# A change to a kernel

A Trainium2 kernel in raw Bass. Each change is traced through the code before it is run; then its result is given, and at the end why.

## The inputs

From the reference program:

~~~python
D_MODEL = 1024
BATCH = 1
SEQ = 256
DEPTH = 2
N_A_LAYERS = DEPTH // 2
N_B_LAYERS = DEPTH - N_A_LAYERS
CHUNK = 128
A_EXPAND = 2
A_WIDTH = A_EXPAND * D_MODEL
A_GROUPS = 16
A_GROUP_DIM = A_WIDTH // A_GROUPS
HEAD_DIM = 64
N_Q_HEADS = D_MODEL // HEAD_DIM
N_KV_HEADS = max(1, N_Q_HEADS // 8)
Q_PER_KV = N_Q_HEADS // N_KV_HEADS
B_WIDTH = N_Q_HEADS * HEAD_DIM
KV_WIDTH = N_KV_HEADS * HEAD_DIM
WINDOW = 128
ROPE_THETA = 10000.0
EPS = 1e-5
N_MIXERS = 2
N_RET_LAYERS = (DEPTH + 1) // 2
N_MLA_LAYERS = DEPTH // 2
DN_ALPHA = (2.0 * DEPTH) ** 0.25
DN_BETA = (8.0 * DEPTH) ** -0.25
LN_EPS = 1e-5
ROPE_BASE = 10000.0
RET_HEADS = 4
RET_DK = D_MODEL // RET_HEADS
RET_DV = 2 * RET_DK
RET_HK = RET_HEADS * RET_DK
RET_HV = RET_HEADS * RET_DV
RET_IN = 2 * RET_HK + 2 * RET_HV
RET_CHUNK = 128
MLA_HEADS = 8
MLA_NOPE = 128
MLA_ROPE = 64
MLA_VDIM = 128
MLA_Q_RANK = 384
MLA_KV_RANK = 256
MLA_IN = MLA_Q_RANK + MLA_KV_RANK + MLA_ROPE
MLA_QBLOCK = 128
PEER_HEADS = 8
def setup_inputs(seed=0):
    out = dict(first_inputs(seed))
    for name, value in second_inputs(seed + 1).items():
        if name != "x":
            out[name + "_2"] = value
    return out
def setup_inputs(seed=0):
    import zlib
    import numpy as np
    out = dict(_drawn_inputs(seed))
    spreads = {}
    factors = {'a_norm_g': 5.345,
     'a_ln_g': 8.0,
     'a_ln_b': 8.0,
     'a_bs': 8.0,
     'kv_norm_g': 8.0,
     'b_kv': 4.573,
     'b_norm_g': 8.0,
     'b_bq': 8.0,
     'b_sinks': 3.894,
     'ret_gn_g_2': 8.0,
     'ret_gn_b_2': 8.0,
     'mla_q_norm_2': 8.0,
     'mla_kv_norm_2': 8.0,
     'peer_u_2': 2.94}
    for name, (base, spread) in spreads.items():
        noise = np.random.default_rng([zlib.crc32(name.encode()), seed]).standard_normal(out[name].shape)
        drawn = base * np.exp(spread * noise) if base else spread * noise
        out[name] = __import__('jax').numpy.asarray(drawn.astype(out[name].dtype))
    for name, factor in factors.items():
        out[name] = (out[name] * factor).astype(out[name].dtype)
    return out
~~~

## The kernel

This version passes the check below. Parts that the changes do not touch are left out, as marked.

~~~python
from contextlib import ExitStack
import numpy as np
import concourse.bass as bass
from concourse import mybir
P = 128
T = 256
NB = T // P
D = 1024
DC = D // P
W_A = 2048
RING = 2
SPLIT = 4
GATED = 23
SPAN = 39
MERGED = 3
# ... lines 16 to 20 left out
HEADS_B, KVH, DH = 16, 2, 64
RET_H, RET_DK, RET_DV = 4, 256, 512
MLA_H, Q_RANK, KV_RANK, ROPE = 8, 384, 256, 64
# ... lines 24 to 64 left out
def first_index(stages):
    at, out = 0, {}
# ... lines 67 to 70 left out
SLAB0, N_SLABS = first_index(SLAB_STAGES)
X0, _ = first_index(X_STAGES)
SLABS = dict(SLAB_STAGES)
XTILES = dict(X_STAGES)
# ... lines 75 to 84 left out
def tiles_before(slab):
    return sum(1 for name, count in SLAB_STAGES for n in range(count)
               if gives_tile(name, n) and SLAB0[name] + n < slab and (SLAB0[name] + n) % 4 == slab % 4)
# ... lines 88 to 94 left out
def build(nc, h_kept, slabs, x_in, cols_in, rows_in, ws_in, keys_in, pos_row, pos_col, rope_in, diff_in, out):
    f32, u32, i32 = mybir.dt.float32, mybir.dt.uint32, mybir.dt.int32
    f32r = mybir.dt.float32r
    ALU, ACT, AX = mybir.AluOpType, mybir.ActivationFunctionType, mybir.AxisListType
    ctx = ExitStack()
    with ctx:
        def sb(name, shape, dt=f32):
            return ctx.enter_context(nc.sbuf_tensor(name, shape, dt))
        made = {}
        def sem(name):
            if name not in made:
                made[name] = ctx.enter_context(nc.semaphore(name))
            return made[name]
# ... lines 108 to 129 left out
        st = sb("st", [P, 8, 6])
        mv = sb("mv", [P, 8, 2])
        rstd = sb("rstd", [P, 8])
        mx = sb("mx", [P, 32])
        negm = sb("negm", [P, 32])
        rsum = sb("rsum", [P, 32])
        esink = sb("esink", [P, 32])
        idle = sb("idle", [P, 1])
        rden = sb("rden", [P, 32])
        GG = [ctx.enter_context(nc.psum_tensor(f"GG{i}", [P, 2, 512], f32)) for i in range(2)]
        G = [GG[i // 2][:, i % 2, :] for i in range(4)]
        XX = [ctx.enter_context(nc.psum_tensor(f"XX{i}", [P, 2, 512], f32)) for i in range(2)]
        X = [XX[i // 2][:, i % 2, :] for i in range(4)]
# ... lines 143 to 154 left out
        def bc(ap, axis, n):
            shape = list(ap.shape)
# ... lines 157 to 176 left out
        B_sink = area(32000, 16)
# ... lines 178 to 183 left out
        B_qT = area(5888, DC, T)
# ... lines 185 to 213 left out
        M_c = area(0, NB, 768)
# ... lines 215 to 219 left out
        M_qn = area(4864, MLA_H, T)
        M_qr = area(6912, NB, 512)
        M_qrT = area(7936, 4, T)
# ... lines 223 to 226 left out
        M_oTh = area_r("M_oTh", 21248, DC, T)
# ... lines 228 to 253 left out
        QUERIES = SLABS["pq0"] - MERGED
# ... lines 255 to 265 left out
        half_done = sem("half_done")
        g_free = [sem(f"g_free{i}") for i in range(4)]
        x_full = sem("x_full")
        x_free = [sem(f"x_free{i}") for i in range(4)]
        dve_step, act_step, pool_step = sem("dve_step"), sem("act_step"), sem("pool_step")
# ... lines 271 to 279 left out
        def at(n, size):
            return bass.ds(n * size, size) if not isinstance(n, int) else slice(n * size, (n + 1) * size)
        def flat(ap):
            names = "abcd"[:len(ap.shape) - 1]
            return ap.rearrange(f"p {' '.join(names)} -> p ({' '.join(names)})")
# ... lines 285 to 288 left out
        def x_read(eng, stage, i=None):
            tiles = range(max(0, XTILES[stage] - 4), XTILES[stage]) if i is None else [i]
# ... lines 291 to 293 left out
        def g_tile(eng, stage, j, n):
            s = SLAB0[stage] + j
            eng.wait_ge(half_done, n * 2 + 2 * (SLAB0[stage] + 1))
            return G[s % 4], g_free[s % 4]
        def w_tile(eng, stage, g, b):
# ... lines 299 to 301 left out
            else:
                eng.wait_ge(half_done, 2 * (SLAB0[stage] + WIDE[stage] * (g + 1)))
            return G[s % 4], g_free[s % 4]
        def g_read(eng, stage):
            for n in range(max(0, SLABS[stage] - 4), SLABS[stage]):
                if gives_tile(stage, n):
                    s = SLAB0[stage] + n
                    eng.wait_ge(g_free[s % 4], tiles_before(s) + 1)
# ... lines 310 to 337 left out
        def _(pe):
# ... lines 339 to 349 left out
            def bank_free(s, r):
                before = tiles_before(s)
                if before or not isinstance(r, int) or r:
                    pe.wait_ge(g_free[s % 4], r + before)
# ... lines 354 to 368 left out
            def project_wide(stage, src, ready=None, first=0, needed=lambda p, half: 2 * p + half + 1, following=None):
# ... lines 370 to 374 left out
                for g in range(first, groups):
# ... lines 376 to 378 left out
                    for p in range(per - 2 if tail else per):
                        for half in range(2):
                            inputs_ready(g, p, half)
                            wide_half(stage, g, p, half, src, range(NB)).then_inc(half_done, 1)
                    if tail:
# ... lines 384 to 388 left out
                        for p, half in ((per - 2, 0), (per - 2, 1), (per - 1, 0)):
                            wide_half(stage, g, p, half, src, [1]).then_inc(half_done, 1)
                        wide_half(stage, g, per - 1, 1, src, [1], [0])
                        following()
                        wide_half(stage, g, per - 1, 1, src, [1], [1]).then_inc(half_done, 1)
            def lead_part(s, out, b, chunks, src, rounded, rest, first, final, between=None, transposed=None):
# ... lines 395 to 407 left out
                def rest_of_activations(half):
# ... lines 409 to 413 left out
                    if b == 1:
                        last.then_inc(half_done, 1)
# ... lines 416 to 447 left out
            def project_slab(s, r, src, k, rows, between=None):
                hi, lo = src
                bank_free(s, r)
                bank = G[s % 4]
                for half in range(2):
# ... lines 453 to 464 left out
                    last.then_inc(half_done, 1)
# ... lines 466 to 473 left out
            def project_merged(l, m):
                s0, pair = SLAB0[f"pq{l}"] + MERGED, m % 2
                s = s0 + m
                if m < 2:
                    for i in range(2):
                        pe.wait_ge(g_free[2 * pair + i], tiles_before(s0 + 2 * pair + i))
                else:
                    pe.wait_ge(*pair_taken(l, m))
                for half in range(2):
                    q = half_ready(s, 0, half)
                    parts = [(4 * half + i, a, slice(i * 256 + a * P, i * 256 + (a + 1) * P)) for i in range(4) for a in range(2)]
# ... lines 485 to 490 left out
                    last.then_inc(half_done, 1)
# ... lines 492 to 530 left out
            def release_used():
                for stage, i in used:
                    pe.wait_ge(x_full, X0[stage] + i + 1)
                    pe.sem_inc(half_done, 1)
                used.clear()
            def attention(name, scores, transposes, values, between=None):
                for kind, k in attention_order(name):
                    stage = f"{name}_{kind}{k}"
                    if kind == "t":
                        if between is not None:
                            between(k, 0)
                        pe.wait_ge(sem(f"p_{name}"), k + 1)
                    if kind == "v":
                        for u in VALUES_OF[name][k]:
                            x_read(pe, f"{name}_t{u}")
                    if kind == "k":
                        if k % 2 == 0:
                            half_ready(SLAB0["m_kv1"], 0, k // 2)
                        keys_values(4 + k, x_begin(stage, 0))
                        if k % 2:
                            half_used(stage, 0)
                        continue
                    if (kind, name) == ("s", "m") and k in (4, 6):
                        x_read(pe, f"m_k{k - 4}")
                    if (kind, name) == ("v", "m") and k >= 2:
                        x_read(pe, f"m_k{2 * k - 3}")
                    tile = x_begin(stage, 0)
                    if kind == "s":
                        last = scores(k, tile)
                    elif kind == "v":
                        last = values(k, tile)
                    else:
                        for to, src in transposes(k):
                            last = nc.tensor.transpose(tile[:, to:to + P], src, ident[:, :])
                    last.then_inc(x_full, 1)
                    if kind == "t":
                        release_used()
                        if between is not None:
                            between(k, 1)
# ... lines 570 to 604 left out
            def gate_chunk(n):
# ... lines 606 to 614 left out
                if c % 4 == 3:
                    last.then_inc(half_done, 1)
# ... lines 617 to 627 left out
            transpose_rows("b_qtr", B_q, tiles=(0, 1, 2))
            gate_chunk(0)
            gate_chunk(1)
            transpose_rows("b_qtr", B_q, tiles=(3,))
# ... lines 632 to 653 left out
            def b_values(k, tile):
                b, i = k // 2, k % 2
                for a in range(4):
                    parts = [(2 * (4 * i + a) + e, kc) for e in range(2) for kc in range(b + 1)]
# ... lines 658 to 698 left out
            def experts(l):
                lead_rows(f"pq{l}", hT, lambda i: transpose_block(f"p_tr{l}", h, f"h_mix{l}", 1, [i]), f"rounded_p_tr{l}",
                          lambda i: x_read(pe, f"p_tr{l}", i))
                def scores(i):
                    b, part = SCORES[i]
                    if part == 1:
                        s = SLAB0[f"pq{l}"] + 2
                        pe.wait_ge(g_free[s % 4], tiles_before(s) + 1)
# ... lines 707 to 745 left out
                def gates(x):
# ... lines 747 to 750 left out
                    for q in range(4):
                        to = X[gate_bank(l, x % 2)][:, q * P:(q + 1) * P]
# ... lines 753 to 770 left out
                def v_slab(j, r, first):
                    for a in range(2):
# ... lines 773 to 776 left out
                        last.then_inc(half_done, 1)
# ... lines 778 to 791 left out
                for d in range(2):
                    for j, a in ((2, 0), (2, 1), (3, 0), (3, 1)):
# ... lines 794 to 796 left out
                        elif d:
                            last.then_inc(half_done, 1)
                pe.wait_ge(x_full, y0 + 4)
                pe.sem_inc(half_done, 1)
# ... lines 801 to 902 left out
            def out_half(p, half, parts=(0, 1)):
# ... lines 904 to 910 left out
                if 1 in parts:
                    last.then_inc(half_done, 1)
# ... lines 913 to 921 left out
        def _(act):
            def row(dst, name, loaded="rows_loaded", a=0, n=None):
                n = ROWN[name] if n is None else n
                src = rows_in[0:1, ROW0[name] + a:ROW0[name] + a + n]
                act.dma_start(dst, src.broadcast_to([P, n])).then_inc(sem(loaded), 16)
# ... lines 927 to 935 left out
            def split_half(s, half, r=0):
                j = s % 2
                act.wait_ge(slab_loaded[j][half], r * 32 + 16 * (s // 2 + 1))
                n = 2 * s + half - SPLIT
                if n >= 0:
                    act.wait_ge(half_done, r * 8 + (n + 1))
                n = columns_of(s)
                nc.scalar.activation(w_hi[:, 2 * j + half, 0:n], ring[j][:, half * 1024:half * 1024 + n],
                                     ACT.Copy).then_inc(hi_ready, 1)
            def split(s, r=0):
                for half in range(2):
                    split_half(s, half, r)
# ... lines 948 to 985 left out
            def seam(stage, name, following, first=None):
# ... lines 987 to 996 left out
                if following:
                    split_half(s0, 1)
                    split_half(s0 + 1, 0)
                if first is not None:
                    first()
                if following:
                    split_half(s0 + 1, 1)
                root_block(name, 1)
            def round_T(stage, to, scale=None, tiles=4):
                for i in range(tiles):
                    tile, _ = x_tile(act, stage, i)
                    for dst, g in zip(to, scale or [None]):
                        if g is None:
                            last = nc.scalar.activation(flat(dst[:, 2 * i:2 * i + 2, :]), tile[:, :], ACT.Copy)
                            continue
                        for a in range(min(2, dst.shape[1] - 2 * i)):
# ... lines 1013 to 1022 stand in the diff
                        tile, free = g_tile(act, stage, (first + j) % 4, n)
                        nc.scalar.activation(flat(dst)[:, at(n, 512)], tile[:, :], func).then_inc(free, 1)
            def take_wide(stage, dst, blocks, then={}, done=None):
                def take(g, b):
                    tile, free = w_tile(act, stage, g, b)
                    nc.scalar.activation(dst[:, b, g * 512:(g + 1) * 512], tile[:, :], ACT.Copy
                                         ).then_inc(sem(done) if done else free, 1)
                for j in range(SLABS[stage]):
# ... lines 1031 to 1034 left out
                    if SLAB0[stage] + j + RING < N_SLABS:
                        split(SLAB0[stage] + j + RING)
                    if j in then:
                        then[j]()
                if 1 in blocks:
                    take(SLABS[stage] // 2 - 1, 1)
            def take_rows(stage, dst, every=1):
                for j, n in slabs_of(stage):
                    if j % every == 0:
# ... lines 1044 to 1050 stand in the diff
                        s, row = units[name][k]
                        act.wait_ge(sem(f"max_{name}"), k + 1)
                        n = s.shape[1]
                        if sinks:
                            nc.scalar.activation(esink[:, row:row + n], esink[:, row:row + n], ACT.Exp)
                        tile, free = x_tile(act, stage, 0)
# ... lines 1057 to 1063 stand in the diff
                        tile, free = x_tile(act, stage, 0)
                        nc.scalar.activation(probsT[name][k], tile[:, :], ACT.Copy).then_inc(free, 1)
                    elif kind == "v" and round_to is not None:
                        tile, _ = x_tile(act, stage, 0)
                        nc.scalar.activation(flat(round_to[:, 2 * k:2 * k + 2, :]), tile[:, :], ACT.Copy
                                             ).then_inc(sem(f"rounded_{name}"), 1)
                    if (kind, k) in then:
                        then[kind, k]()
            root_block("a", 0)
            split_half(0, 0)
# ... lines 1074 to 1076 left out
            split_half(0, 1)
            act.wait_ge(sem("a_scale"), 1)
            for g in range(2):
                nc.scalar.activation(xs[:, 1, g * 512:(g + 1) * 512], h[:, 1, g * 512:(g + 1) * 512], ACT.Copy,
                                     scale=rstd[:, 1:2]).then_inc(sem("xs_a"), 1)
# ... lines 1082 to 1098 left out
            def mix_weights():
                act.dma_start(flat(A_ws), ws_in).then_inc(sem("ws_loaded"), 16)
# ... lines 1101 to 1117 left out
            for i in range(8):
                s = SLAB0["a_g"] + i
                act.wait_ge(half_done, 2 * (s + 1))
                nc.scalar.activation(G[s % 4][:, :], G[s % 4][:, :], ACT.Silu).then_inc(sem("a_silu"), 1)
# ... lines 1122 to 1127 left out
            def keep_residual(b, g):
                s = wide_slab("a_out", g, b)
                act.wait_ge(sem("xs_b"), 2 * b + g + 1)
                nc.scalar.activation(h[:, b, g * 512:(g + 1) * 512], G[s % 4][:, :], ACT.Copy).then_inc(g_free[s % 4], 1)
# ... lines 1132 to 1139 left out
            split_half(SLAB0["b_q"] + RING, 0)
            round_tile("b_tr", hKV_hi, 0, "kv_g", "rounded_kv", "b_rest")
            split_half(SLAB0["b_q"] + RING, 1)
            round_tile("b_tr", hKV_hi, 1, "kv_g", "rounded_kv", "b_rest")
            split_half(SLAB0["b_q"] + 1 + RING, 0)
            round_tile("b_tr", hKV_hi, 2, "kv_g", "rounded_kv", "b_rest")
            split_half(SLAB0["b_q"] + 1 + RING, 1)
# ... lines 1147 to 1149 left out
            take_cols("b_g", B_gT, ACT.Silu, count=1)
            tile, free = x_tile(act, "b_ktr", 0)
            act.wait_ge(sem("pads_zero"), 2)
            nc.scalar.activation(flat(B_kTe)[0:64, :], tile[0:64, :], ACT.Copy)
# ... lines 1154 to 1160 stand in the diff
                    nc.scalar.activation(flat(B_gT)[:, j * 512:(j + 1) * 512], tile[:, :], ACT.Silu).then_inc(free, 1)
# ... lines 1162 to 1168 stand in the diff
                ("t", 9): last_gates})
            seam("b_out", "fin", "r_v", lambda: round_block("r_tr", hT_hi, 0))
            round_block("r_tr", hT_hi, 1)
            take_wide("r_v", R_vh, (0, 1), done="rounded_r_v")
# ... lines 1173 to 1179 left out
            for i in range(RET_H):
                act.wait_ge(sem("r_s_scaled"), i + 1)
                nc.scalar.activation(flat(R_sh[:, i, :, :]), X[(X0["r_s"] + i) % 4][:, :], ACT.Copy
                                     ).then_inc(sem("rounded_r_s"), 1)
            for i in range(8):
                tile, free = x_tile(act, "r_y", i)
                nc.scalar.activation(R_y[:, i % 2, (i // 2) * RET_DV:(i // 2 + 1) * RET_DV], tile[:, :],
                                     ACT.Copy).then_inc(free, 1)
# ... lines 1188 to 1197 left out
            def experts(l):
                round_block(f"p_tr{l}", hT_hi, 1)
                act.wait_ge(sem(f"h_mix{l}"), 2 * NB)
                act.dma_start(flat(keysT), keys_in[l]).then_inc(sem(f"keys_loaded{l}"), 16)
# ... lines 1202 to 1204 left out
                def take_query_columns():
                    for i in range(2):
                        tile, free = x_tile(act, f"p_qt{l}", i)
                        nc.scalar.activation(flat(K_q[:, 2 * i:2 * i + 2, :]), tile[:, :], ACT.Copy).then_inc(free, 1)
# ... lines 1209 to 1214 left out
                def copy_part(m):
                    act.wait_ge(half_done, 2 * (SLAB0[f"pq{l}"] + MERGED + m + 1))
                    if m:
                        act.wait_ge(sem(f"summed{l}"), m)
                    nc.scalar.activation(addend[:, :, :], parts_of(m)[1], ACT.Copy).then_inc(sem(f"part_copied{l}"), 1)
                for n in range(8):
# ... lines 1221 to 1232 left out
                    else:
                        nc.scalar.activation(flat(K_q)[:, at(n, 512)], tile[:, :], ACT.Copy).then_inc(free, 1)
# ... lines 1235 to 1269 left out
                def hot1(x):
# ... lines 1271 to 1274 left out
                    for q in range(4):
                        last = nc.scalar.activation(hot[:, x % 3, q, :], iota[:, :], ACT.Abs,
                                                    bias=picksT[:, 0, 4 * x + q:4 * x + q + 1], scale=-1.0)
                    last.then_inc(sem(f"distance{l}"), 1)
                    act.wait_ge(sem(f"distance{l}"), hot1_count(x))
                    nc.scalar.activation(hot[:, x % 3, :, :], hot[:, x % 3, :, :], ACT.Relu, bias=1.0,
                                         scale=-1.0).then_inc(sem(f"hot1_{l}"), 1)
# ... lines 1282 to 1300 left out
                for n in range(GATED + SPAN, 64):
                    if n == 63:
                        act.wait_ge(half_done, 2 * SLAB0[f"v{l}"] - 1)
                        x_read(act, f"p_w{l}")
                        for j in range(4):
                            nc.scalar.activation(hT_hi[:, j, :], big[:, at(j, T)], ACT.Copy).then_inc(sem(f"gated_hi{l}"), 1)
# ... lines 1307 to 1322 left out
            def round_latents(stage, i, chunks):
                tile, _ = x_tile(act, stage, i)
                for a, c in enumerate(chunks):
                    last = nc.scalar.activation(M_cTh[:, c, :], tile[:, a * T:(a + 1) * T], ACT.Copy, scale=col("m_kvg", c))
                last.then_inc(sem(f"rounded_{stage}"), 1)
            def latent_norm(name, r, a, z):
# ... lines 1329 to 1331 left out
                for b in range(NB):
                    nc.scalar.activation(M_cn[:, b, a:z], M_c[:, b, a:z], ACT.Copy, scale=rstd[:, r + b:r + b + 1]
                                         ).then_inc(sem(f"{name}_ready"), 1)
            def take_keys_values(stage, i, n):
                tile, free = x_tile(act, stage, i)
                if n % 2 == 0:
                    nc.scalar.activation(flat(M_kn[:, n:n + 2, :]), tile[:, :], ACT.Copy).then_inc(free, 1)
# ... lines 1339 to 1349 stand in the diff
                    latent_norm("cnk", 0, 0, KV_RANK)
                if n:
                    split(SLAB0["m_in"] + n + RING)
                if n == 1:
                    round_latents("m_ck", 0, (0, 1))
# ... lines 1355 to 1364 stand in the diff
            tile, free = x_tile(act, "m_krt", 0)
            act.wait_ge(sem("pads_zero"), 5)
            nc.scalar.activation(M_krTe[0:64, :], tile[0:64, 0:T], ACT.Copy)
# ... lines 1368 to 1381 stand in the diff
            seam("m_out", "mix1", "pq1", lambda: round_block("p_tr1", hT_hi, 0))
            experts(1)
        @block.vector
        def _(dve):
            taken = [0]
            def link(ins):
                taken[0] += 1
                ins.then_inc(dve_step, 1)
                dve.wait_ge(dve_step, taken[0])
            V = nc.vector
            def stats(name, rows, centered, gathered=None, middle=None):
                k = 0
                parts = []
                for r in rows:
                    n = r.shape[1]
# ... lines 1397 to 1407 left out
                if centered:
                    V.tensor_scalar(rstd[:, 0:n], mv[:, 0:n, 1], EPS, None, ALU.add).then_inc(sem(f"var_{name}"), 1)
                else:
                    link(V.tensor_tensor(rstd[:, 0:n], mv[:, 0:n, 0], mv[:, 0:n, 0], ALU.mult))
                    V.scalar_tensor_tensor(rstd[:, 0:n], rstd[:, 0:n], EPS, mv[:, 0:n, 1], ALU.add,
                                           ALU.add).then_inc(sem(f"var_{name}"), 1)
# ... lines 1414 to 1417 left out
            def variance(name, b, centered):
                link(V.bn_aggr(mv[:, b, :], st[:, 2 * b:2 * b + 2, :].rearrange("p a b -> p (a b)")))
                mean, var, r = mv[:, b, 0:1], mv[:, b, 1:2], rstd[:, b:b + 1]
                if centered:
                    V.tensor_scalar(r, var, EPS, None, ALU.add).then_inc(sem(f"var_{name}"), 1)
                else:
                    link(V.tensor_scalar(r, mean, mean, EPS, ALU.mult, ALU.add))
                    V.tensor_scalar(r, r, var, None, ALU.add).then_inc(sem(f"var_{name}"), 1)
# ... lines 1426 to 1430 left out
            def norm_block(name, tiles, w, b, between=None):
# ... lines 1432 to 1439 left out
                for g, (tile, free) in enumerate(tiles):
                    V.scalar_tensor_tensor(half_row(h, b, g), tile, rstd[:, b:b + 1], w[:, 1, g * 512:(g + 1) * 512],
                                           ALU.mult, ALU.add).then_inc(sem(f"h_{name}"), 1)
# ... lines 1443 to 1447 left out
            def rest_tile(stage, hi, lo, n, g=None, rounded=None, done=None):
# ... lines 1449 to 1455 left out
                else:
                    for c in range(4):
                        last = V.scalar_tensor_tensor(lo[:, 4 * i + c, b * P:(b + 1) * P], tile[:, c * P:(c + 1) * P],
                                                      col(g, 4 * i + c), hi[:, 4 * i + c, b * P:(b + 1) * P],
                                                      ALU.mult, ALU.subtract)
                last.then_inc(sem(done) if done else free, 1)
            def rest_T(stage, to, scale=None, tiles=4):
                for i in range(tiles):
                    tile, free = x_tile(dve, stage, i)
                    dve.wait_ge(sem(f"rounded_{stage}"), i + 1)
                    for (hi, lo), g in zip(to, scale or [None]):
                        if g is None:
                            last = V.tensor_tensor(flat(lo[:, 2 * i:2 * i + 2, :]), tile[:, :],
                                                   flat(hi[:, 2 * i:2 * i + 2, :]), ALU.subtract)
                            continue
                        for a in range(min(2, lo.shape[1] - 2 * i)):
                            last = V.scalar_tensor_tensor(lo[:, 2 * i + a, :], tile[:, a * T:(a + 1) * T],
                                                          col(g, 2 * i + a), hi[:, 2 * i + a, :], ALU.mult, ALU.subtract)
                    last.then_inc(free, 1)
# ... lines 1475 to 1484 stand in the diff
                     for q in range(4)]
                x1, x2 = x[:, :, :, 0:32], x[:, :, :, 32:64]
                cos, sin = bc(table[:, :, 0, :], 2, n), bc(table[:, :, 1, :], 2, n)
# ... lines 1488 to 1491 left out
                V.tensor_tensor(x1, t[0], t[1], ALU.subtract)
                V.tensor_tensor(x2, t[2], t[3], ALU.add).then_inc(done, 1)
            def rotate_bank(x, n, table, tmp, outs, done):
                nb = x.shape[1]
# ... lines 1496 to 1503 left out
                for y in outs:
                    V.tensor_tensor(y[:, :, :, 0:32], x1, t[0], ALU.subtract)
                    last = V.tensor_tensor(y[:, :, :, 32:64], x2, t[1], ALU.add)
                last.then_inc(done, 1)
            def rest_half(s, half):
# ... lines 1509 to 1525 stand in the diff
                    m = slice(row, row + s.shape[1])
                    x_read(dve, f"{name}_s{k}")
                    if sinks:
                        link(V.tensor_tensor(rsum[:, m], rsum[:, m], esink[:, m], ALU.add))
                    link(V.reciprocal(rden[:, m], rsum[:, m]))
                    for u in range(s.shape[1]):
                        last = V.tensor_scalar(s[:, u, :], s[:, u, :], rden[:, row + u:row + u + 1], None, ALU.mult)
                    last.then_inc(sem(f"p_{name}"), 1)
                maximum(0)
                maximum(1)
                for k in range(UNITS[name]):
                    normalize(k)
                    for i in taken_ahead[k] if k in taken_ahead else []:
                        take_values(i)
                    if k + 2 < UNITS[name]:
                        maximum(k + 2)
                    if k in then:
                        then[k]()
                    for i in taken_at[k] if k in taken_at else []:
                        take_values(i)
# ... lines 1546 to 1583 left out
            def decay_rates():
                dve.wait_ge(sem("decay_exp"), 1)
                V.tensor_scalar(R_lg[:, 1, :], R_lg[:, 0, :], -1.0, 1.0, ALU.mult, ALU.add).then_inc(sem("one_minus"), 1)
# ... lines 1587 to 1607 left out
            for b in range(NB):
                parts = [slice(q * 1024, (q + 1) * 1024) for q in range(2)]
# ... lines 1610 to 1629 left out
            for i in range(8):
# ... lines 1631 to 1633 left out
                V.tensor_tensor(G[s % 4][:, :], G[s % 4][:, :], flat(A_y[:, two, :]), ALU.mult).then_inc(sem("a_times"), 1)
# ... lines 1635 to 1638 left out
                dve.sem_inc(g_free[s % 4], 1)
# ... lines 1640 to 1650 left out
            tiles = [first[0], add_part("a_out", 1.0, 1, 0)]
# ... lines 1652 to 1654 left out
            tiles = [first[1], add_part("a_out", 1.0, 1, 1)]
# ... lines 1656 to 1664 left out
            for i in range(4):
# ... lines 1666 to 1668 left out
                link(V.tensor_tensor(tile[:, :], tile[:, :], B_bq[:, g * 512:(g + 1) * 512], ALU.add))
# ... lines 1670 to 1675 left out
            link(V.tensor_tensor(kv, kv, bc(B_bkv, 1, NB), ALU.add))
            rotate_bank(kv[:, :, 0:P].rearrange("p b (g d) -> p b g d", g=KVH), KVH, B_rope, TMP,
                        [B_kdup[:, :, :, a, :] for a in range(2)], sem("k_rotated"))
            dve.wait_ge(sem("pads_zero"), 3)
            V.tensor_copy(B_vz[:, :, :, 64:128], kv[:, :, P:2 * P].rearrange("p b (g d) -> p b g d", g=KVH)
# ... lines 1681 to 1687 stand in the diff
                return tile[:, :].rearrange("p (a k) -> p a k", a=n)
            def b_gated(k):
                b, i = k // 2, k % 2
                for s in (SLAB0["b_g"] + 2 * i, SLAB0["b_g"] + 2 * i + 1):
                    dve.wait_ge(g_free[s % 4], tiles_before(s) + 1)
                tile, free = x_tile(dve, f"b_v{k}", 0)
                V.tensor_tensor(B_yT[:, 4 * i:4 * i + 4, b * P:(b + 1) * P], tile[:, :].rearrange("p (a t) -> p a t", a=4),
                                B_gT[:, 4 * i:4 * i + 4, b * P:(b + 1) * P], ALU.mult).then_inc(free, 1)
                x_read(dve, f"b_v{k}")
# ... lines 1697 to 1703 stand in the diff
            def final_norm(tiles, b):
                inverse_root("fin", b)
                for g, (tile, free) in enumerate(tiles):
                    V.scalar_tensor_tensor(half_row(h, b, g), tile, rstd[:, b:b + 1], fin_g[:, g * 512:(g + 1) * 512],
# ... lines 1708 to 1711 left out
            tiles = [first[0], add_part("b_out", 1.0, 1, 0)]
            dve.wait_ge(sem("lnw_loaded"), 16)
            variance("fin", 0, False)
            final_norm(tiles, 0)
            tiles = [first[1], add_part("b_out", 1.0, 1, 1)]
# ... lines 1717 to 1720 left out
            def r_v_rest(i):
# ... lines 1722 to 1725 left out
                V.tensor_tensor(R_vl[:, b, part], tile[:, :], R_vh[:, b, part], ALU.subtract).then_inc(free, 1)
            dve.wait_ge(sem("diff_loaded"), 16)
            for i in range(RET_H):
                link(V.tensor_scalar(R_D[:, i, :], R_diff[:, 0, :], R_lg[:, 5, i:i + 1], None, ALU.mult))
                V.scalar_tensor_tensor(R_D[:, i, :], R_diff[:, 1, :], R_lg[:, 5, 4 + i:5 + i], R_D[:, i, :], ALU.mult,
                                       ALU.add).then_inc(sem("decay_arg"), 1)
# ... lines 1732 to 1743 left out
            def r_s_rest(i):
                tile, free = x_tile(dve, "r_s", i)
                dve.wait_ge(sem("rounded_r_s"), i + 1)
                V.tensor_tensor(flat(R_sl[:, i, :, :]), tile[:, :], flat(R_sh[:, i, :, :]), ALU.subtract).then_inc(free, 1)
# ... lines 1748 to 1760 left out
            V.tensor_scalar(rstd[:, 0:8], mv[:, 0:8, 1], EPS, None, ALU.add).then_inc(sem("var_gn"), 1)
# ... lines 1762 to 1773 left out
            for i in range(8):
# ... lines 1775 to 1780 left out
                dve.wait_ge(g_free[s % 4], tiles_before(s) + 1)
# ... lines 1782 to 1791 left out
            def top16(src, best, index, keep_up):
                n, width = len(src), src[0].shape[1]
# ... lines 1794 to 1807 left out
            def experts(l):
                rest_block(f"p_tr{l}", *hT, 1)
                V.memset(big[:, GATED * 512:22528], 1.0).then_inc(sem(f"ungated{l}"), 1)
                def sum_parts(m):
                    first = parts_of(m)[0]
                    to = first if m >= QUERIES else K_q[:, 2 * (MERGED + m):2 * (MERGED + m) + 2, :]
                    dve.wait_ge(sem(f"part_copied{l}"), m + 1)
                    V.tensor_tensor(to, first, addend[:, :, :], ALU.add).then_inc(sem(f"summed{l}"), 1)
# ... lines 1816 to 1881 left out
                V.memset(flat(K_cand), 1.0).then_inc(sem(f"ungated{l}"), 1)
# ... lines 1883 to 1886 left out
                for b in range(NB):
# ... lines 1888 to 1891 left out
                    V.scalar_tensor_tensor(lo, gate, GATE_UNIT, hi, ALU.mult, ALU.subtract).then_inc(free, 1)
# ... lines 1893 to 1959 left out
                def gated(j, key):
# ... lines 1961 to 1963 left out
                    V.tensor_tensor(hT_lo[:, j, :], x, hT_hi[:, j, :], ALU.subtract).then_inc(sem(f"gated_split{l}"), 1)
                def rest_of_weights(j, it):
                    slot = (s0 + j // 2) % RING
                    dve.wait_ge(hi_ready, it * 4 + (2 * s0 + j + 1))
                    V.tensor_tensor(w_lo[:, 2 * slot + j % 2, :], ring[slot][:, (j % 2) * 1024:(j % 2 + 1) * 1024],
                                    w_hi[:, 2 * slot + j % 2, :], ALU.subtract).then_inc(split_ready, 1)
                dve.wait_ge(split_ready, 2 * (s0 + RING))
                with dve.Fori(1, 32) as it:
                    for j in range(4):
                        dve.wait_ge(half_done, it * 4 + (2 * s0 + j - 3))
# ... lines 1974 to 1977 left out
                def add_experts(b):
                    tiles = []
                    for d in range(2):
                        tile, free = x_tile(dve, f"p_y{l}", 2 * b + d)
                        link(V.scalar_tensor_tensor(tile[:, :], half_row(h, b, d), ALPHA, tile[:, :], ALU.mult, ALU.add))
                        last = V.bn_stats(st[:, 2 * b + d, :], tile[:, :])
                        tiles.append((tile[:, :], free))
                    link(last)
                    return tiles
                norm_block(f"ffn{l}", add_experts(0), ffn_w, 0)
                norm_block(f"ffn{l}", add_experts(1), ffn_w, 1,
# ... lines 1989 to 2003 stand in the diff
                link(last)
                for b in range(NB):
                    last = V.tensor_scalar(rstd[:, r + b:r + b + 1], rstd[:, r + b:r + b + 1], mv[:, b, 1:2], None, ALU.add)
                last.then_inc(sem(f"var_{name}"), 1)
                dve.wait_ge(sem(f"std_{name}"), 1)
                V.reciprocal(rstd[:, r:r + NB], rstd[:, r:r + NB]).then_inc(sem(f"inverse_{name}"), 1)
            def rest_latents(stage, i, chunks):
                tile, free = x_tile(dve, stage, i)
                dve.wait_ge(sem(f"rounded_{stage}"), i + 1)
                for a, c in enumerate(chunks):
# ... lines 2014 to 2022 stand in the diff
            for a in range(2):
                last = V.tensor_copy(M_kr[:, :, a, :], M_c[:, :, 640:704])
            last.then_inc(sem("kr_rotated"), 1)
            rest_latents("m_ct", 0, (2, 3))
            rest_latents("m_ct", 1, (4,))
            for i in range(2):
                tile, free = x_tile(dve, "m_qr", i)
                rotate_bank(tile[:, :].rearrange("p (b n d) -> p b n d", b=NB, n=4), 4, rope_row, M_tmp,
# ... lines 2031 to 2037 stand in the diff
                two = slice(2 * i, 2 * i + 2)
                V.tensor_tensor(flat(M_oTl[:, two, :]), tile[:, :], flat(M_oTh[:, two, :]), ALU.subtract).then_inc(free, 1)
# ... lines 2040 to 2046 stand in the diff
                norm_block("mix1", [first[b], add_part("m_out", ALPHA, 1, b)], lnw, b,
                           (lambda: rest_block("p_tr1", *hT, 0)) if b else None)
            experts(1)
        @block.gpsimd
        def _(pool):
            taken = [0]
            def link(ins):
                taken[0] += 1
                ins.then_inc(pool_step, 1)
                pool.wait_ge(pool_step, taken[0])
# ... lines 2057 to 2062 left out
            def split(first, last):
                def one(s, r):
                    j, n = s % 2, columns_of(s)
                    for half in range(2):
                        pool.wait_ge(hi_ready, r * 8 + (2 * s + half + 1))
                        Q.tensor_tensor(w_lo[:, 2 * j + half, 0:n], ring[j][:, half * 1024:half * 1024 + n],
                                        w_hi[:, 2 * j + half, 0:n], ALU.subtract).then_inc(split_ready, 1)
                n = (last - first) // 4
                if n > 1:
                    with pool.Fori(0, n) as it:
                        for j in range(4):
                            one(first + j, it)
                    first += 4 * n
                for s in range(first, last):
                    one(s, 0)
# ... lines 2078 to 2093 left out
            pool.wait_ge(half_done, 2 * SLAB0["b_q"])
            pool.wait_ge(split_ready, 2 * (SLAB0["b_q"] + RING))
            for i, (a, part) in enumerate(((B_kTe, slice(64, P)), (B_kTo, slice(0, 64)), (B_vz, slice(0, P)))):
                Q.memset(flat(a)[part, :], 0.0).then_inc(sem("pads_zero"), 1)
# ... lines 2098 to 2101 left out
            pool.wait_ge(split_ready, 2 * SLAB0["m_in"])
            split(SLAB0["m_in"], SLAB0["m_in"] + RING)
            pool.wait_ge(half_done, 2 * SLAB0["m_in"])
            pool.wait_ge(split_ready, 2 * (SLAB0["m_in"] + RING))
# ... lines 2106 to 2110 left out
def kernel(**inputs):
# ... lines 2112 to 2115 left out
    def halves(s):
        n, _, k, width = s.shape
# ... lines 2118 to 2161 left out
    slabs = np.empty((N_SLABS, P, 2048), f32)
# ... lines 2163 to 2213 left out
~~~

## The check

Each version is built for the chip and then run in the instruction-level simulator with its race detector on. The run must end, and the outputs must be finite and agree with the reference within bounds. A version can fail by a data race, a semaphore race, a deadlock, NaN or inf, wrong values, a read of memory that it has not written, or a refusal by the build. The simulator fills memory that was never written with NaN and refuses most reads of bytes that still belong to an earlier tile.

## Change 1, to the kernel above

~~~diff
--- before.py
+++ after.py
@@ -1013,10 +1013,10 @@
                             last = nc.scalar.activation(dst[:, 2 * i + a, :], tile[:, a * T:(a + 1) * T], ACT.Copy,
                                                         scale=col(g, 2 * i + a))
                     last.then_inc(sem(f"rounded_{stage}"), 1)
-            def take_T(stage, dst, tiles=(0, 2)):
+            def take_T(stage, dst, scale, tiles=(0, 2)):
                 for i in tiles:
                     tile, free = x_tile(act, stage, i)
-                    nc.scalar.activation(flat(dst[:, 2 * i:2 * i + 2, :]), tile[:, :], ACT.Copy).then_inc(free, 1)
+                    nc.scalar.activation(flat(dst[:, 2 * i:2 * i + 2, :]), tile[:, :], ACT.Copy, scale=scale).then_inc(free, 1)
             def take_cols(stage, dst, func=ACT.Copy, every=1, first=0, count=None):
                 for j, n in slabs_of(stage, first, count):
                     if j % every == 0:
@@ -1044,7 +1044,7 @@
                         tile, free = g_tile(act, stage, j, n)
                         nc.scalar.activation(dst[:, :, at(n, 256)], tile[:, :].rearrange("p (b n) -> p b n", b=NB),
                                              ACT.Copy).then_inc(free, 1)
-            def attention(name, sinks, scale, round_to=None, then={}):
+            def attention(name, sinks, round_to=None, then={}):
                 for kind, k in attention_order(name):
                     stage = f"{name}_{kind}{k}"
                     if kind == "s":
@@ -1057,7 +1057,7 @@
                         for u in range(n):
                             keys = s.shape[2]
                             last = nc.scalar.activation(s[:, u, :], tile[:, u * keys:(u + 1) * keys], ACT.Exp,
-                                                        bias=negm[:, row + u:row + u + 1], scale=scale,
+                                                        bias=negm[:, row + u:row + u + 1],
                                                         accum_out=rsum[:, row + u:row + u + 1])
                         last.then_inc(free, 1)
                     elif kind == "t":
@@ -1154,7 +1154,7 @@
             nc.scalar.activation(flat(B_kTo)[64:128, :], tile[64:128, :], ACT.Copy).then_inc(free, 1)
             act.dma_start(flat(R_diff), diff_in).then_inc(sem("diff_loaded"), 16)
             row(fin_g, "fin_g", "lnw_loaded")
-            take_T("b_qtr", B_qT)
+            take_T("b_qtr", B_qT, DH ** -0.5)
             def take_gates(slabs):
                 for j in slabs:
                     tile, free = g_tile(act, "b_g", j, j)
@@ -1162,7 +1162,7 @@
             def last_gates():
                 take_gates([3])
                 split_half(SLAB0["b_out"] + 1, 1)
-            attention("b", True, DH ** -0.5, then={
+            attention("b", True, then={
                 ("t", 0): lambda: split_half(SLAB0["b_g"] + 3, 0), ("t", 1): lambda: split_half(SLAB0["b_g"] + 3, 1),
                 ("t", 3): lambda: split_half(SLAB0["b_out"], 0), ("t", 5): lambda: split_half(SLAB0["b_out"], 1),
                 ("t", 7): lambda: split_half(SLAB0["b_out"] + 1, 0), ("s", 11): lambda: take_gates([1, 2]),
@@ -1339,11 +1339,13 @@
                 else:
                     nc.scalar.activation(M_v[:, :, (n - 1) * P:(n + 1) * P], tile[:, :].rearrange("p (b n) -> p b n", b=NB),
                                          ACT.Copy).then_inc(free, 1)
-                if n == 7:
-                    split(SLAB0["m_out"] + 1)
+                if n > 5:
+                    split_half(SLAB0["m_out"] + 1, n - 6)
             split(SLAB0["m_in"] + RING)
             for n in range(3):
                 tile, free = g_tile(act, "m_in", n, n)
+                if n == 2:
+                    act.wait_ge(sem("m_in_counted"), 1)
                 nc.scalar.activation(M_c[:, :, at(n, 256)], tile[:, :].rearrange("p (b n) -> p b n", b=NB),
                                      ACT.Copy).then_inc(free, 1)
                 if n == 1:
@@ -1355,10 +1357,10 @@
             latent_norm("cnq", NB, KV_RANK, KV_RANK + Q_RANK)
             for hd in range(2):
                 take_keys_values("m_kv", hd, hd)
+            round_latents("m_ct", 0, (2, 3))
+            round_latents("m_ct", 1, (4,))
             split_half(SLAB0["m_q"] + 1, 0)
             take_keys_values("m_kv", 2, 2)
-            round_latents("m_ct", 0, (2, 3))
-            round_latents("m_ct", 1, (4,))
             take_keys_values("m_kw", 0, 3)
             split_half(SLAB0["m_q"] + 1, 1)
             split(SLAB0["m_q"] + 2)
@@ -1368,14 +1370,15 @@
             nc.scalar.activation(M_krTo[64:128, :], tile[64:128, 0:T], ACT.Copy).then_inc(free, 1)
             for i in range(4):
                 tile, free = x_tile(act, "m_qo" if i == 3 else "m_qn", i % 3)
-                nc.scalar.activation(flat(M_qn)[:, 512 * i:512 * (i + 1)], tile[:, :], ACT.Copy).then_inc(free, 1)
+                nc.scalar.activation(flat(M_qn)[:, 512 * i:512 * (i + 1)], tile[:, :], ACT.Copy,
+                                     scale=float(P + ROPE) ** -0.5).then_inc(free, 1)
                 if i == 1:
                     split_half(SLAB0["m_kv1"], 0)
                 if i == 2:
-                    take_T("m_qrt", M_qrT, (1,))
+                    take_T("m_qrt", M_qrT, float(P + ROPE) ** -0.5, (1,))
                     split_half(SLAB0["m_kv1"], 1)
             split_half(SLAB0["m_out"], 0)
-            attention("m", False, float(P + ROPE) ** -0.5, M_oTh, {
+            attention("m", False, M_oTh, {
                 **{("k", i): lambda i=i: take_keys_values(f"m_k{i}", 0, 4 + i) for i in range(4)},
                 ("s", 3): lambda: split_half(SLAB0["m_out"], 1),
                 ("t", 6): lambda: split_half(SLAB0["m_out"] + 2, 0), ("t", 7): lambda: split_half(SLAB0["m_out"] + 2, 1)})
@@ -1475,10 +1478,10 @@
             def split(hi, lo, x):
                 link(V.tensor_copy(hi, x))
                 return V.tensor_tensor(lo, x, hi, ALU.subtract)
-            def take_T(stage, dst, tiles=(1, 3)):
+            def take_T(stage, dst, scale, tiles=(1, 3)):
                 for i in tiles:
                     tile, free = x_tile(dve, stage, i)
-                    V.tensor_copy(flat(dst[:, 2 * i:2 * i + 2, :]), tile[:, :]).then_inc(free, 1)
+                    V.tensor_scalar(flat(dst[:, 2 * i:2 * i + 2, :]), tile[:, :], scale, None, ALU.mult).then_inc(free, 1)
             def rotate(x, n, table, tmp, done):
                 nb = x.shape[1]
                 t = [tmp[:, q * (nb * n * 32):(q + 1) * (nb * n * 32)].rearrange("p (b n f) -> p b n f", b=nb, n=n)
@@ -1509,17 +1512,18 @@
                 dve.wait_ge(hi_ready, 2 * s + half + 1)
                 V.tensor_tensor(w_lo[:, 2 * (s % 2) + half, :], ring[s % 2][:, half * 1024:(half + 1) * 1024],
                                 w_hi[:, 2 * (s % 2) + half, :], ALU.subtract).then_inc(split_ready, 1)
-            def attention(name, sinks, scale, prepare, take_values, taken_at, then={}, taken_ahead={}):
+            def attention(name, sinks, prepare, take_values, taken_at, then={}, taken_ahead={}):
                 def maximum(k):
                     s, row = units[name][k]
                     m = slice(row, row + s.shape[1])
-                    link(V.tensor_reduce(mx[:, m], prepare(k), AX.X, ALU.max))
-                    if sinks:
-                        head = row % 16
-                        sink = B_sink[:, head:head + s.shape[1]]
-                        link(V.scalar_tensor_tensor(mx[:, m], mx[:, m], scale, sink, ALU.mult, ALU.max))
-                        V.tensor_tensor(esink[:, m], sink, mx[:, m], ALU.subtract)
-                    V.tensor_scalar(negm[:, m], mx[:, m], -1.0 if sinks else -scale, None, ALU.mult
+                    if not sinks:
+                        V.tensor_reduce(negm[:, m], prepare(k), AX.X, ALU.max, negate=True).then_inc(sem(f"max_{name}"), 1)
+                        return
+                    link(V.tensor_reduce(mx[:, m], prepare(k), AX.X, ALU.max, negate=True))
+                    head = row % 16
+                    link(V.scalar_tensor_tensor(negm[:, m], B_sink[:, head:head + s.shape[1]], -1.0, mx[:, m],
+                                                ALU.mult, ALU.min))
+                    V.tensor_tensor(esink[:, m], B_sink[:, head:head + s.shape[1]], negm[:, m], ALU.add
                                     ).then_inc(sem(f"max_{name}"), 1)
                 def normalize(k):
                     s, row = units[name][k]
@@ -1681,7 +1685,7 @@
                           ).then_inc(sem("vz_ready"), 1)
             dve.wait_ge(sem("vz_ready"), 1)
             dve.sem_inc(free, 1)
-            take_T("b_qtr", B_qT)
+            take_T("b_qtr", B_qT, DH ** -0.5)
             def b_unit(k):
                 n = units["b"][k][0].shape[1]
                 tile, _ = x_tile(dve, f"b_s{k}", 0)
@@ -1697,7 +1701,7 @@
                 split(*[x[:, 4 * i:4 * i + 4, b * P:(b + 1) * P] for x in (B_yh, B_yl, B_yT)]
                       ).then_inc(sem("b_y_ready"), 1)
             dve.wait_ge(split_ready, 2 * (SLAB0["b_g"] + 3))
-            attention("b", True, DH ** -0.5, b_unit, b_gated, {10: [0], 11: [2, 1, 3]}, {
+            attention("b", True, b_unit, b_gated, {10: [0], 11: [2, 1, 3]}, {
                 2: lambda: rest_half(SLAB0["b_g"] + 3, 0), 3: lambda: rest_half(SLAB0["b_g"] + 3, 1),
                 5: lambda: rest_half(SLAB0["b_out"], 0), 7: lambda: rest_half(SLAB0["b_out"], 1),
                 9: lambda: rest_half(SLAB0["b_out"] + 1, 0), 11: lambda: rest_half(SLAB0["b_out"] + 1, 1)})
@@ -1989,15 +1993,22 @@
                            (lambda: rest_block("m_tr", *hT, 0)) if l == 0 else None)
             experts(0)
             rest_block("m_tr", *hT, 1)
-            def latent_variance(name, r, a, z, slabs):
-                for n in slabs:
-                    s = SLAB0["m_in"] + n
-                    dve.wait_ge(g_free[s % 4], tiles_before(s) + 1)
+            def latent_stats(n, parts):
+                s = SLAB0["m_in"] + n
+                dve.wait_ge(g_free[s % 4], tiles_before(s) + 1)
+                for i, (to, at, width) in enumerate(parts):
+                    last = V.bn_stats(to, M_c[:, i // (len(parts) // NB), at:at + width])
+                link(last)
+            def last_latent_stats():
+                s = SLAB0["m_in"] + 2
+                dve.wait_ge(half_done, 2 * (s + 1))
                 for b in range(NB):
-                    last = V.bn_stats(st[:, b, :], M_c[:, b, a:z])
-                link(last)
-                for b in range(NB):
-                    last = V.bn_aggr(mv[:, b, :], st[:, b, :])
+                    last = V.bn_stats(st[:, 3 * b + 2, :], G[s % 4][:, b * 256:b * 256 + P])
+                last.then_inc(sem("m_in_counted"), 1)
+                dve.wait_ge(sem("m_in_counted"), 1)
+            def latent_variance(name, r, gathered):
+                for b, parts in enumerate(gathered):
+                    last = V.bn_aggr(mv[:, b, :], parts)
                 link(last)
                 for b in range(NB):
                     last = V.tensor_scalar(rstd[:, r + b:r + b + 1], mv[:, b, 0:1], mv[:, b, 0:1], EPS, ALU.mult, ALU.add)
@@ -2014,9 +2025,14 @@
                     last = V.scalar_tensor_tensor(M_cTl[:, c, :], tile[:, a * T:(a + 1) * T], col("m_kvg", c),
                                                   M_cTh[:, c, :], ALU.mult, ALU.subtract)
                 last.then_inc(free, 1)
-            latent_variance("cnk", 0, 0, KV_RANK, (0,))
+            latent_stats(0, [(st[:, b, :], 0, KV_RANK) for b in range(NB)])
+            latent_variance("cnk", 0, [st[:, b, :] for b in range(NB)])
             rest_latents("m_ck", 0, (0, 1))
-            latent_variance("cnq", NB, KV_RANK, KV_RANK + Q_RANK, (1, 2))
+            latent_stats(1, [(st[:, 3 * b + i, :], KV_RANK + P * i, P) for b in range(NB) for i in range(2)])
+            last_latent_stats()
+            latent_variance("cnq", NB, [st[:, 3 * b:3 * b + 3, :].rearrange("p a b -> p (a b)") for b in range(NB)])
+            s = SLAB0["m_in"] + 2
+            dve.wait_ge(g_free[s % 4], tiles_before(s) + 1)
             kr = M_c[:, :, 640:704].unsqueeze(2)
             rotate(kr, 1, rope_row, M_tmp, sem("kr_rot"))
             dve.wait_ge(sem("kr_rot"), 1)
@@ -2031,7 +2047,7 @@
                             [M_qr[:, :, i * 256:(i + 1) * 256].rearrange("p b (n d) -> p b n d", n=4)], sem("mq_rotated"))
                 dve.wait_ge(sem("mq_rotated"), i + 1)
                 dve.sem_inc(free, 1)
-            take_T("m_qrt", M_qrT, (0,))
+            take_T("m_qrt", M_qrT, float(P + ROPE) ** -0.5, (0,))
             def m_rest(i):
                 tile, free = x_tile(dve, f"m_v{i}", 0)
                 dve.wait_ge(sem("rounded_m"), i + 1)
@@ -2040,7 +2056,7 @@
             def m_unit(k):
                 tile, _ = x_tile(dve, f"m_s{k}", 0)
                 return tile[:, :].rearrange("p (b k) -> p b k", b=NB)
-            attention("m", False, float(P + ROPE) ** -0.5, m_unit, m_rest, {6: [1], 7: [2, 3]}, taken_ahead={4: [0]})
+            attention("m", False, m_unit, m_rest, {6: [1], 7: [2, 3]}, taken_ahead={4: [0]})
             first = add_first("m_out", ALPHA)
             dve.wait_ge(sem("lnw_loaded"), 16 * 7)
             for b in range(NB):
~~~

### Trace

1. The main hunks, in order.
- ACT `take_T`: gains `scale`, applied in the Copy out of an X bank.
- ACT `attention`: loses `scale`; the Exp keeps only `bias=negm`.
- ACT b calls: `B_qT` scaled by `DH ** -0.5`.
- `take_keys_values`: `split(m_out+1)` at n == 7 becomes `split_half(…, n - 6)` for n > 5; touches `w_hi`, `half_done`, `hi_ready`.
- ACT `m_in` loop: new wait `m_in_counted >= 1` before the n == 2 copy.
- ACT order: `round_latents("m_ct", …)` moves ahead of `split_half(m_q+1, 0)` and `take_keys_values("m_kv", 2, 2)`.
- ACT `M_qn`, `M_qrT`: scaled by 192 ** -0.5.
- DVE `take_T`: `tensor_copy` becomes `tensor_scalar` mult.
- DVE `maximum`: rewritten with `negate=True`; `mx`, `negm`, `esink`, `max_{name}`.
- DVE latent statistics: `st` rows 0..5, a direct `bn_stats` of `G[s % 4]`, `m_in_counted`, a moved `g_free` wait.
- DVE m calls: scale passed to `take_T("m_qrt")`.

2. Is every query tile scaled once? For b, ACT takes tiles (0, 2) and DVE tiles (1, 3), both with 0.125: all four. For m, `M_qn` i = 0..3 is scaled on ACT; `M_qrT` (4 chunks, two tiles) has tile 1 on ACT and tile 0 on DVE, both scaled. Both score terms carry the factor. Operands are fp32 PSUM in, SBUF out, with an immediate: legal on both engines. The lines forming the scores and any mask are left out.

3. Arithmetic of `maximum`. Without sinks, `negm` = −max(scores), and the Exp computes exp(s − max). With sinks, `mx` = −max; `negm` = min(−sink, −max) = −max(sink, max); `esink` = sink + `negm`, the old sink − max(…). The values match, provided `negate=True` negates the result; the Trainium skill does not say whether `tensor_reduce` takes that keyword.

4. Same-engine ordering in `maximum`. The reduce is `link`ed before the read of `mx`, the `scalar_tensor_tensor` is `link`ed before the read of `negm`, and the last instruction writes `esink` and raises `max_b`. ACT's `wait_ge(max_b, k + 1)` therefore follows both writes. For m the single reduce carries the increment, one per k as ACT expects. `B_sink`, `mx` and `negm` all start at partition 0. Does dropping the `link` for m lose an order? `link` orders only DVE after DVE, and DVE does not read `negm` in `normalize`, which begins with `x_read(dve, "m_s{k}")`. Nothing is lost there.

5. Statistics layout. `m_in` slab n lands in `M_c[:, :, 256n:256n+256]`. Query latents are columns 256..640. `latent_stats(1, …)` has 4 parts, `len(parts) // NB` = 2: i = 0, 1 give b = 0, columns 256 and 384, rows 0, 1; i = 2, 3 give b = 1, rows 3, 4. `last_latent_stats` reads bank columns 0..128 and 256..384, which are `M_c` columns 512..640 of b = 0, 1, into rows 2 and 5. `bn_aggr` gathers rows 0..2 and 3..5, three equal groups of 128, every row written. `st` has 8 rows.

6. Ordering on `st`. The cnk `bn_aggr` reads of rows 0, 1 are `link`ed before `latent_stats(1)` rewrites them. That call ends in `link(last)`; `last_latent_stats` ends in `dve.wait_ge(m_in_counted, 1)`, so `bn_aggr` reads landed data. The semaphore has one increment and two waits at 1.

7. The new PSUM read. With s = SLAB0["m_in"] + 2, DVE waits `half_done >= 2(s+1)`; ACT's `g_tile` with n = 2 waits 4 + 2(SLAB0+1), the same value, so the matmuls are complete. The Trainium skill, PSUM — Partial Sum Buffer, states that two engines on one bank and quadrant collide even when both read. ACT's copy is held by `act.wait_ge(sem("m_in_counted"), 1)`, and `g_free` for that bank rises only after that copy, so PE's next write follows both readers. DVE's later read of `M_c[:, :, 640:704]` is behind the re-added `g_free` wait.

8. Can `m_in_counted` close a cycle? DVE reaches it after `rest_latents("m_ck")`, needing `rounded_m_ck`, which ACT raises at n == 1, before its new wait; `std_cnk` comes from `latent_norm("cnk")`, also at n == 1; `g_free` of slab 1 comes from the n == 1 copy. Slab 2's weights were split by `split(m_in + RING)` before the loop. Every need is met by earlier ACT instructions.

9. The earlier `split_half(m_out+1, 0)`. Let S = SLAB0["m_out"]. It waits `half_done >= 2(S+1) − 4 + 1` = 2S − 1, and half 1 waits 2S. `split_half(S, 0)` before attention needs 2S − 3, and `split_half(S, 1)` at ("s", 3) needs 2S − 2. The `m_k` steps use slab `m_kv1`: `half_ready(m_kv1, 0, k // 2)`, with `half_used` at k = 1 and k = 3. If `m_kv1` is S − 1, which fits the split order, 2S − 1 means half 0 of `m_kv1` is released and 2S means half 1.

10. When does that release happen? `half_used` is left out. `release_used` walks a `used` list of (stage, i), does `pe.sem_inc(half_done, 1)`, and in the printed lines is called only under `kind == "t"`; `half_used(stage, 0)` has the same argument shape. Suppose the release is deferred to the next "t" step. In the passing code ACT, after `take(m_k3)`, blocks until 2S, and the release of k = 3 comes at the first "t" after k3. That passes, so PE reaches this "t" needing nothing ACT issues after `m_k3`. In the new code ACT blocks after `take(m_k2)` until 2S − 1, released at the first "t" after k1. Is there a "t" between k1 and k2, or one PE reaches without ACT's steps after k2? `attention_order` is left out. If a "t" lies between k1 and k2, PE raises 2S − 1 without depending on ACT's position after k2. If the first such "t" came after k2, it needs `p_m` from the Exp of its unit, normally issued steps earlier, plus a free X bank four tiles back. The printed lines show no cycle.

11. Counts of `hi_ready`: the sequence remains S half 0, S half 1 at ("s", 3), S+1 halves, S+2 halves, provided s3 precedes k2. `x_read(pe, m_k{k-4})` ties s4 to k0 and s6 to k2, placing k2 between the early scores and s6; the exact position is left out. `take_keys_values("m_kv", …)` uses n ≤ 3, so n > 5 fires only for `m_k2` and `m_k3`.

12. Moved `round_latents("m_ct")`. It needs the `m_ct` tiles from PE before ACT has taken `m_kv` tile 2 and split `m_q+1`. The PE order and `X_STAGES` are left out. A cycle through the banks needs an `m_ct` tile to reuse the bank of `m_kv` tile 2, four tiles apart; `m_ct` has two tiles and formerly followed directly, so the distances are at most about two. The transposes need `cnq_ready`, raised above, and no weights.

13. Weighing. Scaling, softmax algebra, statistics indices and semaphore counts agree on the printed lines. Possible faults rest on unseen text: a hang or count disorder at `split_half(m_out+1, 0)`, the reordered `m_ct` rounding, the `negate` keyword. The riskiest new access is DVE's `bn_stats` of `G[s % 4]`, closed by the `half_done` wait and ACT's `m_in_counted` wait. The version is expected to pass.

Verdict before the run: it passes the check (chance of passing: 77 in 100).

### Result

The version passed the check. It also gave the right result on a Trainium2 chip.

## Why change 1 passed

A near version failed with a data race:

~~~text
PsumBankConflict: PSUM bank conflict (core 0): Activation READ(GG0) and the earlier DVE READ(GG0) both use PSUM bank 1, partitions 0-31, and nothing orders them: the earlier instruction is DVE instruction #1629 and engine Activation is only synchronized with DVE instructions through #1627.
Prior Instruction I-17696 : DVE BNStats out=[dt.float32@st_set+6:[[48, 128], [1, 6]]] in=[dt.float32@GG0_set+768:[[1024, 128], [1, 256]]]  update:S[dve_step]++1
Current Instruction I-13791 : ACT Activation wait:S[half_done]>=428 out=[dt.float32@big_set:[[32768, 128], [768, 2], [1, 256]]] in=[dt.float32@GG0_set+512:[[1024, 128], [1, 512]], 0, 1, 0] func=ActivationFunctionType.Copy  update:S[g_free1]++1
~~~

From that version to this one:

~~~diff
--- before.py
+++ after.py
@@ -1345,4 +1345,6 @@
             for n in range(3):
                 tile, free = g_tile(act, "m_in", n, n)
+                if n == 2:
+                    act.wait_ge(sem("m_in_counted"), 1)
                 nc.scalar.activation(M_c[:, :, at(n, 256)], tile[:, :].rearrange("p (b n) -> p b n", b=NB),
                                      ACT.Copy).then_inc(free, 1)
@@ -1993,9 +1995,16 @@
             rest_block("m_tr", *hT, 1)
             def latent_stats(n, parts):
-                dve.wait_ge(half_done, 2 * (SLAB0["m_in"] + n + 1))
-                bank = G[(SLAB0["m_in"] + n) % 4][:, :].rearrange("p (b n) -> p b n", b=NB)
+                s = SLAB0["m_in"] + n
+                dve.wait_ge(g_free[s % 4], tiles_before(s) + 1)
                 for i, (to, at, width) in enumerate(parts):
-                    last = V.bn_stats(to, bank[:, i // (len(parts) // NB), at:at + width])
+                    last = V.bn_stats(to, M_c[:, i // (len(parts) // NB), at:at + width])
                 link(last)
+            def last_latent_stats():
+                s = SLAB0["m_in"] + 2
+                dve.wait_ge(half_done, 2 * (s + 1))
+                for b in range(NB):
+                    last = V.bn_stats(st[:, 3 * b + 2, :], G[s % 4][:, b * 256:b * 256 + P])
+                last.then_inc(sem("m_in_counted"), 1)
+                dve.wait_ge(sem("m_in_counted"), 1)
             def latent_variance(name, r, gathered):
                 for b, parts in enumerate(gathered):
@@ -2017,10 +2026,12 @@
                                                   M_cTh[:, c, :], ALU.mult, ALU.subtract)
                 last.then_inc(free, 1)
-            latent_stats(0, [(st[:, b, :], 0, 256) for b in range(NB)])
+            latent_stats(0, [(st[:, b, :], 0, KV_RANK) for b in range(NB)])
             latent_variance("cnk", 0, [st[:, b, :] for b in range(NB)])
             rest_latents("m_ck", 0, (0, 1))
-            latent_stats(1, [(st[:, 3 * b + i, :], 128 * i, 128) for b in range(NB) for i in range(2)])
-            latent_stats(2, [(st[:, 3 * b + 2, :], 0, 128) for b in range(NB)])
+            latent_stats(1, [(st[:, 3 * b + i, :], KV_RANK + P * i, P) for b in range(NB) for i in range(2)])
+            last_latent_stats()
             latent_variance("cnq", NB, [st[:, 3 * b:3 * b + 3, :].rearrange("p a b -> p (a b)") for b in range(NB)])
+            s = SLAB0["m_in"] + 2
+            dve.wait_ge(g_free[s % 4], tiles_before(s) + 1)
             kr = M_c[:, :, 640:704].unsqueeze(2)
             rotate(kr, 1, rope_row, M_tmp, sem("kr_rot"))
~~~

The most fragile place was the new `V.bn_stats(st[:, 3 * b + 2, :], G[s % 4][...])`, which reads the PSUM bank that ACT also copies into `M_c`. The rule comes from the Trainium skill, PSUM — Partial Sum Buffer: two engines on one bank and quadrant collide even when both only read. The message enforces the same rule.

In the near version `latent_stats` itself waited on `half_done` alone before it read each `m_in` bank. ACT's `g_tile` waits on that same count, so for slab 0 nothing orders the two readers against each other. The message shows this: BNStats I-17696 reads 256 columns at `GG0_set+768` into `st_set+6` (block 1, row 1), and Copy I-13791 reads `GG0_set+512` into `big_set` at offset 0, both in bank 1. That is slab 0.

This version reads slabs 0 and 1 from `M_c` in SBUF, after `dve.wait_ge(g_free[s % 4], tiles_before(s) + 1)`. Only slab 2 is read from PSUM, and `act.wait_ge(sem("m_in_counted"), 1)` holds ACT's copy until the last `bn_stats` completes. `g_free` rises on that copy, so PE's next write follows both readers. Dropping only that wait is not run; it would likely conflict on slab 2's bank. The chip run gave the right result.

The trace in hindsight. The forecast was right. Step 7 named the deciding rule, the read-against-read collision, and the `m_in_counted` wait for slab 2; the conflict in the message is on slab 0, which the read from `M_c` removes. Step 8 is false in "Every need is met by earlier ACT instructions": `half_done >= 2 * (s + 1)` is raised by PE, and `rounded_m_ck` needs a PE tile; the left-out PE order closes those. Steps 9 and 10 rested on a guess (`m_kv1` as S − 1, a deferred `half_used`), steps 11 and 12 on the left-out `attention_order` and `X_STAGES`. The run settles them: no hang from the earlier `split_half` or the moved `round_latents("m_ct")`, and `negate=True` builds and gives right values, on the chip too.

To carry over. When a change makes VectorE read a PSUM bank that ScalarE also copies out, check that a semaphore orders the two readers against each other and that the bank's free signal follows both; a shared wait on the matmul count does not order them.
